# A change to a kernel

A Trainium2 kernel in Tile for eight cores. Each change is traced through the code before it is run; then its result is given, and at the end why.

## The inputs

From the reference program:

~~~python
D_MODEL = 2048
BATCH = 1
SEQ = 256
DEPTH = 1
CHUNK = 64
MIX_WIDTH = D_MODEL
RET_HEADS = 4
RET_DIM = MIX_WIDTH // 2 // RET_HEADS
RET_WIDTH = RET_HEADS * RET_DIM
ATT_Q_HEADS = 16
ATT_KV_HEADS = 2
ATT_GROUP = ATT_Q_HEADS // ATT_KV_HEADS
ATT_DIM = (MIX_WIDTH - RET_WIDTH) // ATT_Q_HEADS
ATT_WIDTH = ATT_Q_HEADS * ATT_DIM
ATT_KV_WIDTH = ATT_KV_HEADS * ATT_DIM
WINDOW = 128
WINDOW_CHUNKS = WINDOW // CHUNK
D_FF = 5632
CONV_WIDTH = 3
RET_ROT_BASE = 10000.0
EPS = 1e-6
IN_WIDTH = 4 * RET_WIDTH + ATT_WIDTH + 2 * ATT_KV_WIDTH
N_MOD = 6
kernel_name = "hybrid_retention_swa_convglu_adaln"
_drawn_inputs = setup_float32
def setup_float32(seed: int = 0) -> dict:
    key = jax.random.key(0)
    ks = jax.random.split(key, 20)
    f32 = jnp.float32
    n = lambda k, shape, s: jax.random.normal(k, shape, f32) * s
    return {
        "x": n(ks[0], (BATCH, SEQ, D_MODEL), 1.0),
        "c": n(ks[1], (BATCH, D_MODEL), 1.0),
        "w_ada": n(ks[2], (DEPTH, D_MODEL, N_MOD * D_MODEL), 0.5 * D_MODEL ** -0.5),
        "b_ada": n(ks[3], (DEPTH, N_MOD * D_MODEL), 0.02),
        "g_mix": 1.0 + n(ks[4], (DEPTH, D_MODEL), 0.05),
        "w_in": n(ks[5], (DEPTH, D_MODEL, IN_WIDTH), D_MODEL ** -0.5),
        "b_in": n(ks[6], (DEPTH, IN_WIDTH), 0.02),
        "sinks": n(ks[7], (DEPTH, ATT_Q_HEADS), 1.0),
        "w_out": n(ks[8], (DEPTH, MIX_WIDTH, D_MODEL), MIX_WIDTH ** -0.5),
        "g_ffn": 1.0 + n(ks[9], (DEPTH, D_MODEL), 0.05),
        "w_up": n(ks[10], (DEPTH, D_MODEL, 2 * D_FF), D_MODEL ** -0.5),
        "w_conv": n(ks[11], (DEPTH, CONV_WIDTH, D_FF), CONV_WIDTH ** -0.5),
        "b_conv": n(ks[12], (DEPTH, D_FF), 0.02),
        "w_down": n(ks[13], (DEPTH, D_FF, D_MODEL), D_FF ** -0.5),
        "w_final_ada": n(ks[14], (D_MODEL, 2 * D_MODEL), 0.5 * D_MODEL ** -0.5),
        "b_final_ada": n(ks[15], (2 * D_MODEL,), 0.02),
        "g_final": 1.0 + n(ks[16], (D_MODEL,), 0.05),
    }
def setup_float32(seed=0):
    import zlib
    import numpy as np
    out = dict(_drawn_inputs(seed))
    spreads = {}
    factors = {'g_mix': 4.289, 'b_in': 6.597, 'sinks': 8.0, 'g_ffn': 3.695, 'b_conv': 8.0}
    for name, (base, spread) in spreads.items():
        noise = np.random.default_rng([zlib.crc32(name.encode()), seed]).standard_normal(out[name].shape)
        drawn = base * np.exp(spread * noise) if base else spread * noise
        out[name] = __import__('jax').numpy.asarray(drawn.astype(out[name].dtype))
    for name, factor in factors.items():
        out[name] = (out[name] * factor).astype(out[name].dtype)
    return out
def setup_inputs():
    return {k: jnp.asarray(v).astype(jnp.bfloat16) for k, v in setup_float32(0).items()}
~~~

## The kernel

This version passes the check below. Parts that the changes do not touch are left out, as marked.

~~~python
import numpy as np
import ml_dtypes
import concourse.bass as bass
import concourse.tile as tile
from concourse import mybir
F32 = mybir.dt.float32
BF = mybir.dt.bfloat16
AF = mybir.ActivationFunctionType
ALU = mybir.AluOpType
AX = mybir.AxisListType
EIGHT = ("core_a", "core_b", "hbm")
EPS = 1e-6
def input_shard_spec():
    return {
        "x": (None, None, EIGHT),
        "g_mix": (None, EIGHT),
        "g_ffn": (None, EIGHT),
        "g_final": (EIGHT,),
        "w_out": (None, None, EIGHT),
        "w_conv": (None, None, EIGHT),
        "b_conv": (None, EIGHT),
        "w_down": (None, EIGHT, None),
    }
def _tables():
# ... lines 25 to 30 left out
    D = np.zeros((8, 128, 3, 128), np.float32)
# ... lines 32 to 50 left out
def kernel(tc, ins, outs):
    nc = tc.nc
    G = [list(range(8))]
    out = outs[0]
    T = _tables()
# ... lines 56 to 58 left out
    dt_idb = nc.inline_tensor(T["idb"], name="t_idb")
# ... lines 60 to 62 left out
    j = pid // 2
    with tc.sbuf_pool(name="sb", bufs=1) as sb, tc.sbuf_pool(name="wk", bufs=2) as wk, tc.sbuf_pool(
        name="adw", bufs=24
    ) as adw, tc.psum_pool(name="ps", bufs=1) as ps:
        def bank(shape, name, dt, tag, bufs):
            t = ps.tile([128, 512 * (4 // mybir.dt.size(dt))], dt, name=name, tag=tag, bufs=bufs)
            n = int(np.prod(shape[1:]))
            v = t[0 : shape[0], 0:n]
            return v if len(shape) == 2 else v.rearrange("p (a b) -> p a b", a=shape[1])
        def acc(shape, name, dt=F32):
            return bank(shape, name, dt, "acc", 6)
        def ms(shape, name, dt=F32):
            return bank(shape, name, dt, "ms", 2)
        cT = sb.tile([128, 16], BF, name="cT")
        nc.sync.dma_start(out=cT[:], in_=ins["c"][0, :].rearrange("(p k) -> p k", p=128))
        xo = sb.tile([128, 2, 256], BF, name="xo")
        nc.sync.dma_start(out=xo[:], in_=ins["x"][0].rearrange("(h p) c -> p h c", p=128))
        idb = sb.tile([128, 128], BF, name="idb")
        nc.scalar.dma_start(out=idb[:], in_=dt_idb[:, :])
        vrow = sb.tile([65, 2560], BF, name="vrow")
        voff = {}
        cur = {0: 0, 32: 0, 64: 0}
        def vload(name, src, n, a=None, pr=0):
            o = cur[pr]
            voff[name] = (pr, o)
            dst = vrow[pr : pr + 1, o : o + n]
            if a is not None:
                dst = dst.rearrange("o (a b) -> o a b", a=a)
            nc.gpsimd.dma_start(out=dst, in_=src)
            cur[pr] += n
        own = 256 * pid
        vload("b_ada", ins["b_ada"][0:1, :].rearrange("o (a b) -> o a b", a=6)[:, :, bass.ds(own, 256)], 1536, 6)
        vload("g_mix", ins["g_mix"][0:1, :], 256)
        off = [256 * j + 1024 * p2, 4096 + 256 * j - 2048 * p2, 5120 - p2 * (2048 - 256 * j)]
        for s in range(3):
            vload(f"b_in{s}", ins["b_in"][0:1, bass.ds(off[s], 256)], 256)
        vload("g_ffn", ins["g_ffn"][0:1, :], 256, pr=64)
        vload("w_conv", ins["w_conv"][0:1].rearrange("o k f -> o (k f)"), 2112, pr=32)
        vload("b_conv", ins["b_conv"][0:1, :], 704, pr=64)
        vload("g_fin", ins["g_final"][:].rearrange("(o f) -> o f", o=1), 256, pr=64)
        vload(
            "b_fin",
            ins["b_final_ada"][:].rearrange("(o a b) -> o a b", o=1, a=2)[:, :, bass.ds(own, 256)],
            512,
            2,
            64,
        )
        sinkr = sb.tile([1, 4], BF, name="sinkr")
        nc.gpsimd.dma_start(out=sinkr[:], in_=ins["sinks"][0:1, bass.ds(4 * j, 4)])
        wada = ins["w_ada"][0].rearrange("(p k) n -> p k n", p=128)
        wfin = ins["w_final_ada"].rearrange("(p k) n -> p k n", p=128)
        def ada_load(m):
            tiles = []
            for q in range(4):
                t = adw.tile([128, 4, 256], BF, name=f"ada{m}_{q}", tag="w2k")
                if m < 6:
                    src = wada[:, 4 * q : 4 * q + 4, bass.ds(m * 2048 + own, 256)]
                else:
                    src = wfin[:, 4 * q : 4 * q + 4, bass.ds((m - 6) * 2048 + own, 256)]
                nc.sync.dma_start(out=t[:], in_=src)
                tiles.append(t)
            return tiles
        adaw = {}
        adaw[1] = ada_load(1)
        adaw[0] = ada_load(0)
        idf = sb.tile([128, 128], F32, name="idf")
        nc.scalar.dma_start(out=idf[:], in_=dt_idf[:, :])
        rot = sb.tile([128, 2, 256], F32, name="rot")
        Dt = sb.tile([128, 3, 128], F32, name="Dt")
        sel = sb.tile([128, 128], BF, name="sel")
        win = {}
        def win_load(s):
            for q in range(4):
                t = adw.tile([128, 4, 256], BF, name=f"win{s}_{q}", tag="w2k")
                src = ins["w_in"][0].rearrange("(k p) n -> p k n", p=128)[:, 4 * q : 4 * q + 4, bass.ds(off[s], 256)]
                nc.sync.dma_start(out=t[:], in_=src)
                win[s, q] = t
        win_load(0)
        nc.sync.dma_start(out=rot[:], in_=dt_rot[:, :, :])
        win_load(1)
        nc.sync.dma_start(out=Dt[:], in_=dt_D[bass.ds(pid, 1)].rearrange("o p b t -> p (o b) t"))
        nc.sync.dma_start(out=sel[:], in_=dt_sel[bass.ds(pid, 1)].rearrange("o p t -> p (o t)"))
        win_load(2)
        wout = []
        for q in range(4):
            t = adw.tile([128, 4, 256], BF, name=f"wout{q}", tag="w2k")
            nc.sync.dma_start(out=t[:], in_=ins["w_out"][0].rearrange("(k p) n -> p k n", p=128)[:, 4 * q : 4 * q + 4, :])
            wout.append(t)
        adaw[2] = ada_load(2)
        adaw[4] = ada_load(4)
        adaw[3] = ada_load(3)
        GW = [384, 320]
        G0 = [0, 384]
        wup = {}
        wtail = sb.tile([128, 16, 128], BF, name="wtail")
        wupv = ins["w_up"][0].rearrange("(k p) n -> p k n", p=128)
        for g in range(2):
            for q in range(8):
                t = sb.tile([128, 2, 2, GW[g]], BF, name=f"wup{g}_{q}")
                for ab in range(2):
                    nc.sync.dma_start(
                        out=t[:, :, ab, :],
                        in_=wupv[:, 2 * q : 2 * q + 2, bass.ds(5632 * ab + G0[g] + 704 * pid, GW[g])],
                    )
                wup[g, q] = t
                if g == 1:
                    nc.gpsimd.tensor_copy(
                        out=wtail[:, 2 * q : 2 * q + 2, :].rearrange("p k (a f) -> p k a f", a=2), in_=t[:, :, :, 256:320]
                    )
        KT = [128] * 5 + [64]
        wdn = {}
        for k in range(6):
            for hh in range(2):
                t = adw.tile([128, 4, 256], BF, name=f"wdn{k}_{hh}", tag="w2k")
                v = t[0 : KT[k]].rearrange("p a b -> p (a b)")
                nc.sync.dma_start(out=v, in_=ins["w_down"][0, 128 * k : 128 * k + KT[k], 1024 * hh : 1024 * hh + 1024])
                wdn[k, hh] = v
        adaw[5] = ada_load(5)
        adaw[7] = ada_load(7)
        adaw[6] = ada_load(6)
        onesf = sb.tile([128, 128], F32, name="onesf")
        nc.vector.memset(onesf[:], 1.0)
        halff = sb.tile([128, 128], F32, name="halff")
        nc.vector.memset(halff[:], 0.5)
        negh = sb.tile([128, 1], F32, name="negh")
        nc.vector.memset(negh[:], -0.5)
        oneb = sb.tile([128, 1], BF, name="oneb")
        nc.vector.memset(oneb[:], 1.0)
        cth = sb.tile([128, 16], F32, name="cth")
        nc.scalar.activation(cth[:], cT[:], AF.Tanh, scale=0.5)
        cact2 = sb.tile([128, 16], F32, name="cact2")
        nc.vector.scalar_tensor_tensor(out=cact2[:], in0=cth[:], scalar=1.0, in1=cT[:], op0=ALU.add, op1=ALU.mult)
        cact = sb.tile([128, 16], BF, name="cact")
        nc.vector.tensor_scalar(out=cact[:], in0=cact2[:], scalar1=0.5, scalar2=None, op0=ALU.mult)
        sq1 = wk.tile([128, 256], BF, name="sq1", tag="sq1")
        ss1 = sb.tile([128, 2], F32, name="ss1")
        for h in range(2):
            nc.scalar.activation(sq1[:], xo[:, h, :], AF.Square, accum_out=ss1[:, h : h + 1])
        xT = sb.tile([128, 2, 256], BF, name="xT")
# ... lines 202 to 206 left out
        vcol = sb.tile([128, 64], F32, name="vcol")
# ... lines 208 to 210 left out
        pcol = {pr: acc([128, 20], f"pcol{pr}") for pr in base}
        def col(src, n=128):
            pr, src_ap = src
            c = ccur[pr]
            lc = c - base[pr]
            nc.tensor.matmul(pcol[pr][0:n, lc : lc + 1], src_ap, oneb[pr : pr + 1, 0:1], start=True, stop=True)
            ccur[pr] += 1
            return c
        def vsl(name, o, n=128):
            pr, v = voff[name]
            return pr, vrow[pr : pr + 1, v + o : v + o + n]
        def colcopy(pr, c0, c1):
            nc.vector.tensor_copy(out=vcol[:, c0:c1], in_=pcol[pr][:, c0 - base[pr] : c1 - base[pr]])
        C = {}
# ... lines 225 to 247 left out
        for pr, c in ((32, C["w_conv", 0, 0]), (32, C["w_conv", 1, 0]), (32, C["w_conv", 2, 0]), (64, C["b_conv", 0])):
# ... lines 249 to 252 left out
        onesrow = sb.tile([1, 128], BF, name="onesrow")
        nc.vector.memset(onesrow[:], 1.0)
        nc.tensor.matmul(psk[:], onesrow[:], sinkr[:], start=True, stop=True)
        sinkc = sb.tile([128, 4], F32, name="sinkc")
        nsink = sb.tile([128, 4], F32, name="nsink")
        nc.vector.tensor_copy(out=sinkc[:], in_=psk[:])
        nc.vector.tensor_scalar(out=nsink[:], in0=psk[:], scalar1=-1.0, scalar2=None, op0=ALU.mult)
        mod = sb.tile([128, 16], F32, name="mod")
        def ada(m):
            pm = ms([128, 2], f"pm{m}")
            for ct in range(2):
                for k in range(16):
                    nc.tensor.matmul(
                        pm[:, ct : ct + 1],
                        adaw[m][k // 4][:, k % 4, 128 * ct : 128 * ct + 128],
# ... lines 268 to 270 left out
                    )
            c0 = C["b_ada", m, 0]
            nc.vector.tensor_tensor(out=mod[:, 2 * m : 2 * m + 2], in0=pm[:], in1=vcol[:, c0 : c0 + 2], op=ALU.add)
        def gscale(m, gname):
            t = sb.tile([128, 2], F32, name=f"gs{m}")
            c0 = C[gname, 0]
            nc.vector.scalar_tensor_tensor(
                out=t[:], in0=mod[:, 2 * m : 2 * m + 2], scalar=1.0, in1=vcol[:, c0 : c0 + 2], op0=ALU.add, op1=ALU.mult
            )
            return t
        W = 132
        def allgather(src, shape, name, dt=BF, rep="R p c f -> S p R c f"):
            if len(shape) == 4 or shape[2] > 8:
                n = int(np.prod(shape[1:]))
                dst = sb.tile([128, 8 * 2 * W], BF, name=name, tag="ag", bufs=6)[:, 0:n]
                if len(shape) == 4:
                    dst = dst.rearrange("p (r c f) -> p r c f", r=8, c=2)
                else:
                    dst = dst.rearrange("p (r c) -> p r c", r=8)
            else:
                dst = sb.tile(shape, dt, name=name)
            with tc.collective(replica_groups=G, shared_outs=[dst[:]], sems=1) as cc:
                (r,) = cc.sems
                inc = cc.remote_dma_broadcast_einops(dst[:], src, remote_sem=r, repeat=rep)
                cc.wait_inc(r, inc, acquire=[dst[:]])
            return dst
        def msggather(msg, name):
            dst = sb.tile([128, 8 * 2 * W], BF, name=name, tag="ag", bufs=6)
            d32 = dst[:].bitcast(F32).rearrange("p (r c) -> p r c", r=8)
            with tc.collective(replica_groups=G, shared_outs=[d32], sems=1) as cc:
                (r,) = cc.sems
                inc = cc.remote_dma_broadcast_einops(
                    d32, msg[:].rearrange("p c f -> p (c f)").bitcast(F32), remote_sem=r, repeat="R p c -> S p R c"
                )
                cc.wait_inc(r, inc, acquire=[d32])
            return dst[:].rearrange("p (r c f) -> p r c f", r=8, c=2)
        def rstd_bcast(ssum, name, lhs, scale, dst=None):
            v = wk.tile([128, 1], F32, name=f"rv_{name}", tag="rv")
            nc.vector.tensor_scalar(out=v[:], in0=ssum, scalar1=scale, scalar2=EPS, op0=ALU.mult, op1=ALU.add)
            r = sb.tile([128, 1], F32, name=f"rr_{name}")
            nc.gpsimd.tensor_tensor(out=r[:], in0=v[:], in1=negh[:], op=ALU.pow)
            if lhs is None:
                return r
            d = wk.tile([128, 128], F32, name=f"rd_{name}", tag="rd")
            nc.vector.tensor_scalar(out=d[:], in0=idf[:], scalar1=r[:], scalar2=None, op0=ALU.mult)
            pb = ms([128, 128], f"pb_{name}")
            nc.tensor.matmul(pb[:], lhs[:], d[:], start=True, stop=True)
            if dst is None:
                dst = wk.tile([128, 128], F32, name=f"rb_{name}", tag="rb")
            nc.scalar.copy(out=dst[:], in_=pb[:])
            return dst
        ada(1)
        gs1 = gscale(1, "g_mix")
        ada(0)
        m1 = []
        for h in range(2):
            t = sb.tile([128, 2, W], BF, name=f"msg1_{h}")
            nc.vector.memset(t[:, :, 128:W], 0.0)
            for ct in range(2):
                nc.vector.tensor_scalar(
                    out=t[:, ct, 0:128], in0=xT[:, ct, 128 * h : 128 * h + 128], scalar1=gs1[:, ct : ct + 1], scalar2=None, op0=ALU.mult
                )
            if h == 0:
                nc.vector.tensor_copy(out=t[:, :, 128], in_=mod[:, 0:2])
            nc.vector.tensor_copy(out=t[:, 0, 130:132].bitcast(F32), in_=ss1[:, h : h + 1])
            m1.append(msggather(t, f"m1all{h}"))
        def sumsq(mall, name):
            s = wk.tile([128, 1], F32, name=f"sm_{name}", tag="sm")
            nc.vector.tensor_reduce(out=s[:], in_=mall[:, :, 0, 130:132].bitcast(F32).rearrange("p r o -> p (r o)"), axis=AX.X, op=ALU.add)
            return s
        rb1 = []
        for h in range(2):
            t = sb.tile([128, 128], F32, name=f"rb1_{h}")
            rstd_bcast(sumsq(m1[h], f"1{h}")[:], f"1{h}", onesf, 1.0 / 2048, dst=t)
            rb1.append(t)
        bias1 = sb.tile([128, 6], F32, name="bias1")
        def proj(s, h):
            p = acc([128, 2, W], f"pj{s}{h}")
            N = 129 if h == 0 else 128
            for o in range(2):
                for k in range(16):
                    w = win[s, k // 4]
                    if s == 0:
                        l = w[:, k % 4, :].rearrange("p (c two) -> p two c", two=2)[:, o, :]
                    else:
                        l = w[:, k % 4, 128 * o : 128 * o + 128]
                    nc.tensor.matmul(p[:, o, 0:N], l, m1[h][:, k // 2, k % 2, 0:N], start=k == 0, stop=k == 15)
            if h == 0:
                c0 = C["b_in", s, 0]
                nc.vector.tensor_tensor(out=bias1[:, 2 * s : 2 * s + 2], in0=p[:, :, 128], in1=vcol[:, c0 : c0 + 2], op=ALU.add)
            return p
        def rb_b(rb, n):
            return rb[:].unsqueeze(1).to_broadcast([128, n, 128])
        rq = sb.tile([128, 2, 256], BF, name="rq")
        def seg0(h):
            p = proj(0, h)
            t = wk.tile([128, 2, 128], F32, name=f"s0t{h}", tag="s0t")
            nc.vector.tensor_tensor(out=t[:], in0=p[:, :, 0:128], in1=rb_b(rb1[h], 2), op=ALU.mult)
            tok = slice(128 * h, 128 * h + 128)
            u = wk.tile([128, 4, 128], F32, name=f"s0u{h}", tag="s0u")
            for i, (a, b) in enumerate([(0, 0), (1, 1), (0, 1), (1, 0)]):
                nc.vector.scalar_tensor_tensor(
                    out=u[:, i, :], in0=t[:, a, :], scalar=bias1[:, a : a + 1], in1=rot[:, b, tok], op0=ALU.add, op1=ALU.mult
                )
            nc.vector.tensor_tensor(out=rq[:, 0, tok], in0=u[:, 0, :], in1=u[:, 1, :], op=ALU.subtract)
            nc.gpsimd.tensor_tensor(out=rq[:, 1, tok], in0=u[:, 2, :], in1=u[:, 3, :], op=ALU.add)
            return allgather(rq[:, :, tok], [128, 8, 2, 128], f"qall{h}")
        qall = [seg0(0), seg0(1)]
        s1t = sb.tile([128, 2, 256], BF, name="s1t")
        s2t = sb.tile([128, 2, 320], BF, name="s2t")
        nc.vector.memset(s2t[:, :, 0:64], 0.0)
        def seg12(s, h):
            p = proj(s, h)
            t = wk.tile([128, 2, 128], F32, name=f"s{s}t{h}", tag="s0t")
            nc.vector.tensor_tensor(out=t[:], in0=p[:, :, 0:128], in1=rb_b(rb1[h], 2), op=ALU.mult)
            for ct in range(2):
                dst = s1t[:, ct, 128 * h : 128 * h + 128] if s == 1 else s2t[:, ct, 64 + 128 * h : 192 + 128 * h]
                nc.scalar.activation(dst, t[:, ct, :], AF.Identity, bias=bias1[:, 2 * s + ct : 2 * s + ct + 1])
        seg12(1, 0)
        seg12(1, 1)
# ... lines 391 to 396 left out
        vn = sb.tile([128, 2, 256], BF, name="vn")
        kd = sb.tile([128, 320], BF, name="kd")
        mixs = []
        qsel = sb.tile([128, 2, 256], BF, name="qsel")
        kr = rq
        def mixer(h):
            tok = slice(128 * h, 128 * h + 128)
            both = sb.tile([128, 2, 2, 128], BF, name=f"both{h}")
# ... lines 405 to 412 left out
            vw = wk.tile([128, 2, 64], BF, name=f"vw{h}", tag="vw")
            nc.vector.tensor_copy(out=vw[:], in_=pv[:])
            S = [acc([128, 2, 128], f"S{h}{hb}") for hb in range(2)]
# ... lines 416 to 426 left out
            mx = wk.tile([128, 2, 2], F32, name=f"mx{h}", tag="mx")
# ... lines 428 to 432 left out
            ngm = wk.tile([128, 4], F32, name=f"ngm{h}", tag="ngm")
            nc.vector.scalar_tensor_tensor(out=ngm[:], in0=mxf, scalar=-0.125, in1=nsink[:], op0=ALU.mult, op1=ALU.min)
            P = wk.tile([128, 4, 128], BF, name=f"P{h}", tag="P")
            den = wk.tile([128, 4], F32, name=f"den{h}", tag="den")
# ... lines 437 to 440 left out
            es = wk.tile([128, 4], F32, name=f"es{h}", tag="es")
# ... lines 442 to 444 left out
            rden = wk.tile([128, 4], F32, name=f"rden{h}", tag="rden")
# ... lines 446 to 450 left out
            PT = wk.tile([128, 4, 128], BF, name=f"PT{h}", tag="PT")
# ... lines 452 to 478 left out
            ST = wk.tile([128, 2, 128], BF, name=f"ST{h}", tag="ST")
            b0 = blocks[0][1]
            nc.vector.tensor_tensor(out=ST[:, 0:nb, :], in0=pst[:], in1=Dt[:, b0 : b0 + nb, :], op=ALU.mult)
            pro = acc([128, 2, 128], f"pro{h}")
            for ct in range(2):
                for i, (sblk, _) in enumerate(blocks):
                    nc.tensor.matmul(
                        pro[:, ct, :], vn[:, sblk, 128 * ct : 128 * ct + 128], ST[:, i, :], start=i == 0, stop=i == nb - 1
                    )
            sq = wk.tile([128, 2, 128], BF, name=f"rsq{h}", tag="rsq")
            nc.scalar.activation(sq[:], pro[:], AF.Square)
            pss = ms([128, 1], f"pss{h}")
            for ct in range(2):
                nc.tensor.matmul(pss[:], sq[:, ct, :], oneb[:], start=ct == 0, stop=ct == 1)
            rb = rstd_bcast(pss[:], f"ro{h}", halff, 1.0 / 256)
            g = s2t[:, :, 64 + 128 * h : 192 + 128 * h]
            tg = wk.tile([128, 2, 128], BF, name=f"tg{h}", tag="tg")
            nc.scalar.activation(tg[:], g, AF.Tanh, scale=0.5)
            gg = wk.tile([128, 2, 128], F32, name=f"gg{h}", tag="gg")
            nc.vector.scalar_tensor_tensor(out=gg[:], in0=tg[:], scalar=1.0, in1=g, op0=ALU.add, op1=ALU.mult)
            nc.vector.tensor_tensor(out=gg[:], in0=gg[:], in1=rb_b(rb, 2), op=ALU.mult)
            nc.vector.tensor_tensor(out=both[:, 1], in0=pro[:], in1=gg[:], op=ALU.mult)
            mine = sb.tile([128, 2, 128], BF, name=f"mixm{h}")
            nc.vector.tensor_copy(out=mine[:], in_=both[:, bass.ds(p2, 1)].rearrange("p o c t -> p (o c) t"))
            return allgather(mine[:], [128, 8, 2, 128], f"mixall{h}")
        x2 = sb.tile([128, 2, 256], F32, name="x2")
        m2 = [None, None]
        def outproj(h, mixall):
            tok = slice(128 * h, 128 * h + 128)
            p = acc([128, 2, 128], f"pw{h}")
            order = [(R, ct) for R in range(8) for ct in range(2)]
            for o in range(2):
                for i, (R, ct) in enumerate(order):
                    k = (R // 2) * 2 + ct + (0 if R % 2 else 8)
                    nc.tensor.matmul(
                        p[:, o, :], wout[k // 4][:, k % 4, 128 * o : 128 * o + 128], mixall[:, R, ct, :], start=i == 0, stop=i == 15
                    )
            msg = sb.tile([128, 2, W], BF, name=f"msg2_{h}")
            nc.vector.memset(msg[:, :, 128:W], 0.0)
            sq = wk.tile([128, 2, 128], BF, name=f"sq2{h}", tag="rsq")
            for ct in range(2):
                nc.vector.scalar_tensor_tensor(
                    out=x2[:, ct, tok], in0=p[:, ct, :], scalar=mod[:, 4 + ct : 5 + ct], in1=xT[:, ct, tok], op0=ALU.mult, op1=ALU.add
                )
                nc.vector.tensor_scalar(out=msg[:, ct, 0:128], in0=x2[:, ct, tok], scalar1=gs2[:, ct : ct + 1], scalar2=None, op0=ALU.mult)
            nc.scalar.activation(sq[:], x2[:, :, tok], AF.Square)
            pss = ms([128, 1], f"pss2{h}")
            for ct in range(2):
                nc.tensor.matmul(pss[:], sq[:, ct, :], oneb[:], start=ct == 0, stop=ct == 1)
            if h == 0:
                nc.vector.tensor_copy(out=msg[:, :, 128], in_=mod[:, 6:8])
            nc.vector.tensor_copy(out=msg[:, 0, 130:132].bitcast(F32), in_=pss[:])
            m2[h] = msggather(msg, f"m2all{h}")
        mixA = mixer(0)
        mixB = mixer(1)
        outproj(0, mixA)
        outproj(1, mixB)
        abuf = sb.tile([128, 6, 258], BF, name="abuf")
        glu = sb.tile([128, 6, 256], BF, name="glu")
        biasu = sb.tile([128, 12], F32, name="biasu")
        cst = sb.tile([128, 6], F32, name="cst")
        wsum = sb.tile([128, 6], F32, name="wsum")
        cw = [C["w_conv", k, 0] for k in range(3)]
        nc.vector.tensor_tensor(out=wsum[:], in0=vcol[:, cw[0] : cw[0] + 6], in1=vcol[:, cw[1] : cw[1] + 6], op=ALU.add)
        nc.vector.tensor_tensor(out=wsum[:], in0=wsum[:], in1=vcol[:, cw[2] : cw[2] + 6], op=ALU.add)
        rb2 = []
        def wupg(h, g):
            N = 129 if h == 0 else 128
            tok = slice(128 * h, 128 * h + 128)
            pa = acc([128, 3, W], f"pa{h}{g}")
            nb = 3 if g == 0 else 2
            pb = acc([128, 3, W], f"pbb{h}{g}")
            for i in range(3):
                for k in range(16):
                    w = wup[g, k // 2]
                    l = w[:, k % 2, 0, 128 * i : 128 * i + 128] if (g == 0 or i < 2) else wtail[:, k, :]
                    nc.tensor.matmul(pa[:, i, 0:N], l, m2[h][:, k // 2, k % 2, 0:N], start=k == 0, stop=k == 15)
                if i < nb:
                    for k in range(16):
                        w = wup[g, k // 2]
                        nc.tensor.matmul(
                            pb[:, i, 0:N], w[:, k % 2, 1, 128 * i : 128 * i + 128], m2[h][:, k // 2, k % 2, 0:N], start=k == 0, stop=k == 15
                        )
            f0 = 3 * g
            if h == 0:
                nc.vector.tensor_copy(out=biasu[:, f0 : f0 + nb], in_=pa[:, 0:nb, 128])
                nc.vector.tensor_copy(out=biasu[:, 6 + f0 : 6 + f0 + nb], in_=pb[:, 0:nb, 128])
                if g == 1:
                    nc.vector.tensor_copy(out=biasu[0:64, 5:6], in_=pa[0:64, 2, 128:129])
                    nc.vector.tensor_copy(out=biasu[0:64, 11:12], in_=pa[64:128, 2, 128:129])
                for (pr, fs) in ([(128, slice(f0, f0 + 3))] if g == 0 else [(128, slice(3, 5)), (64, slice(5, 6))]):
                    cb = C["b_conv", 0]
                    nc.vector.tensor_tensor(out=cst[0:pr, fs], in0=biasu[0:pr, fs], in1=wsum[0:pr, fs], op=ALU.mult)
                    nc.vector.tensor_tensor(
                        out=cst[0:pr, fs], in0=cst[0:pr, fs], in1=vcol[0:pr, cb + fs.start : cb + fs.stop], op=ALU.add
                    )
                    for z in range(2):
# ... lines 576 to 579 left out
            bb = wk.tile([128, 3, 128], F32, name=f"bb{h}{g}", tag="bb")
# ... lines 581 to 586 left out
            cv = wk.tile([128, 3, 128], F32, name=f"cv{h}{g}", tag="cv")
            th = wk.tile([128, 3, 128], BF, name=f"th{h}{g}", tag="th")
            for i in range(3):
# ... lines 590 to 599 left out
                for k in (1, 0):
                    nc.vector.scalar_tensor_tensor(
# ... lines 602 to 605 left out
                        op0=ALU.mult,
                        op1=ALU.add,
                    )
                nc.scalar.activation(th[0:pr, i, :], cv[0:pr, i, :], AF.Tanh, scale=0.5)
                nc.vector.scalar_tensor_tensor(
                    out=cv[0:pr, i, :], in0=bb[0:pr, i, :], scalar=biasu[0:pr, 6 + f : 7 + f], in1=cv[0:pr, i, :], op0=ALU.add, op1=ALU.mult
                )
                nc.vector.scalar_tensor_tensor(
                    out=glu[0:pr, f, tok], in0=th[0:pr, i, :], scalar=1.0, in1=cv[0:pr, i, :], op0=ALU.add, op1=ALU.mult
                )
        def wdown(h):
            tok = slice(128 * h, 128 * h + 128)
            part = sb.tile([128, 8 * 2 * W], BF, name=f"part{h}", tag="ag", bufs=6)[:, 0:2048].rearrange(
                "p (o t) -> p o t", o=16
            )
            for qd in range(4):
                p = acc([128, 4, 128], f"pd{h}{qd}")
                for i in range(4):
                    o = 4 * qd + i
                    for k in range(6):
                        nc.tensor.matmul(
                            p[:, i, :], wdn[k, o // 8][:, 128 * (o % 8) : 128 * (o % 8) + 128], glu[0 : KT[k], k, tok], start=k == 0, stop=k == 5
                        )
                if qd % 2 == 0:
                    nc.vector.tensor_copy(out=part[:, 4 * qd : 4 * qd + 4, :], in_=p[:])
                else:
                    nc.scalar.copy(out=part[:, 4 * qd : 4 * qd + 4, :], in_=p[:])
            red = sb.tile([128, 2, 128], BF, name=f"red{h}")
            with tc.collective(replica_groups=G, shared_outs=[red[:]], shared_ins=[part[:]], sems=1) as cc:
                (r,) = cc.sems
                inc = cc.remote_dma_broadcast_einops(
                    red[:], part[:], remote_sem=r, reduce="R p (S c) t -> S p c t", op=ALU.add
                )
                cc.wait_inc(r, inc, acquire=[red[:]], acquire_for_writing=[part[:]])
            return red
        hg = sb.tile([128, 2], F32, name="hg")
        fsb = sb.tile([128, 256], F32, name="fsb")
        def final(h, red, gs3):
            tok = slice(128 * h, 128 * h + 128)
            x3 = wk.tile([128, 2, 128], F32, name=f"x3{h}", tag="x3")
            x3s = wk.tile([128, 2, 128], BF, name=f"x3s{h}", tag="x3s")
            sq = wk.tile([128, 2, 128], BF, name=f"sq3{h}", tag="rsq")
            for ct in range(2):
                nc.vector.scalar_tensor_tensor(
                    out=x3[:, ct, :], in0=red[:, ct, :], scalar=hg[:, ct : ct + 1], in1=x2[:, ct, tok], op0=ALU.mult, op1=ALU.add
                )
            nc.scalar.activation(sq[:], x3[:], AF.Square)
            pss = ms([128, 1], f"pss3{h}")
            for ct in range(2):
                nc.tensor.matmul(pss[:], sq[:, ct, :], oneb[:], start=ct == 0, stop=ct == 1)
            ss = wk.tile([128, 1], F32, name=f"ss3{h}", tag="ss3")
            nc.vector.tensor_copy(out=ss[:], in_=pss[:])
            ssall = allgather(ss[:], [128, 8, 1], f"ssall{h}", F32, "R p c -> S p R c")
            pt = ms([128, 256], f"pt3{h}", BF)
            for ct in range(2):
                nc.vector.tensor_scalar(out=x3s[:, ct, :], in0=x3[:, ct, :], scalar1=gs3[:, ct : ct + 1], scalar2=None, op0=ALU.mult)
                nc.tensor.transpose(pt[:, 128 * ct : 128 * ct + 128], x3s[:, ct, :], idb[:])
            sm = wk.tile([128, 1], F32, name=f"sm3{h}", tag="sm")
            nc.vector.tensor_reduce(out=sm[:], in_=ssall[:].rearrange("p r o -> p (r o)"), axis=AX.X, op=ALU.add)
            r = rstd_bcast(sm[:], f"3{h}", None, 1.0 / 2048)
            y = sb.tile([128, 256], BF, name=f"y{h}")
            nc.vector.scalar_tensor_tensor(out=y[:], in0=pt[:], scalar=r[:], in1=fsb[:], op0=ALU.mult, op1=ALU.add)
            yall = allgather(y[:], [128, 8, 256], f"yall{h}", BF, "R p c -> S p R c")
            with tc.If(pid == 0):
                nc.sync.dma_start(out=out[0, tok, :], in_=yall[:].rearrange("p r c -> p (r c)"))
        for h in range(2):
            t = sb.tile([128, 128], F32, name=f"rb2_{h}")
            rstd_bcast(sumsq(m2[h], f"2{h}")[:], f"2{h}", onesf, 1.0 / 2048, dst=t)
            rb2.append(t)
            wupg(h, 0)
            wupg(h, 1)
        ada(5)
        ada(7)
        ada(6)
        nc.vector.tensor_scalar(out=hg[:], in0=mod[:, 10:12], scalar1=0.5, scalar2=None, op0=ALU.mult)
        gs3 = gscale(7, "g_fin")
        pf = ms([128, 256], "pf")
        for ct in range(2):
            d = wk.tile([128, 128], F32, name=f"fd{ct}", tag="rd")
            nc.vector.tensor_scalar(out=d[:], in0=idf[:], scalar1=mod[:, 12 + ct : 13 + ct], scalar2=None, op0=ALU.mult)
            nc.tensor.matmul(pf[:, 128 * ct : 128 * ct + 128], onesf[:], d[:], start=True, stop=True)
        nc.vector.tensor_copy(out=fsb[:], in_=pf[:])
        redA = wdown(0)
        redB = wdown(1)
        final(0, redA, gs3)
        final(1, redB, gs3)
~~~

## The check

Each version is built for the chip and then run in the instruction-level simulator with its race detector on. The run must end, and the outputs must be finite and agree with the reference within bounds. A version can fail by a data race, a semaphore race, a deadlock, NaN or inf, wrong values, a read of memory that it has not written, or a refusal by the build. The simulator fills memory that was never written with NaN and refuses most reads of bytes that still belong to an earlier tile. Tile gives a tile its slot at its first write; tiles of one tag take their slots in the order in which the code first writes them, while other ready work may be reordered; a deadlock over slots is found when the kernel is built.

## Change 1, to the kernel above

~~~diff
--- before.py
+++ after.py
@@ -1,3 +1,4 @@
+import contextlib
 import numpy as np
 import ml_dtypes
 import concourse.bass as bass
@@ -82,20 +83,20 @@
         vrow = sb.tile([65, 2560], BF, name="vrow")
         voff = {}
         cur = {0: 0, 32: 0, 64: 0}
-        def vload(name, src, n, a=None, pr=0):
+        def vload(name, src, n, a=None, pr=0, eng=None):
             o = cur[pr]
             voff[name] = (pr, o)
             dst = vrow[pr : pr + 1, o : o + n]
             if a is not None:
                 dst = dst.rearrange("o (a b) -> o a b", a=a)
-            nc.gpsimd.dma_start(out=dst, in_=src)
+            (eng or nc.gpsimd).dma_start(out=dst, in_=src)
             cur[pr] += n
         own = 256 * pid
-        vload("b_ada", ins["b_ada"][0:1, :].rearrange("o (a b) -> o a b", a=6)[:, :, bass.ds(own, 256)], 1536, 6)
-        vload("g_mix", ins["g_mix"][0:1, :], 256)
+        vload("b_ada", ins["b_ada"][0:1, :].rearrange("o (a b) -> o a b", a=6)[:, :, bass.ds(own, 256)], 1536, 6, eng=nc.scalar)
+        vload("g_mix", ins["g_mix"][0:1, :], 256, eng=nc.scalar)
         off = [256 * j + 1024 * p2, 4096 + 256 * j - 2048 * p2, 5120 - p2 * (2048 - 256 * j)]
         for s in range(3):
-            vload(f"b_in{s}", ins["b_in"][0:1, bass.ds(off[s], 256)], 256)
+            vload(f"b_in{s}", ins["b_in"][0:1, bass.ds(off[s], 256)], 256, eng=nc.scalar)
         vload("g_ffn", ins["g_ffn"][0:1, :], 256, pr=64)
         vload("w_conv", ins["w_conv"][0:1].rearrange("o k f -> o (k f)"), 2112, pr=32)
         vload("b_conv", ins["b_conv"][0:1, :], 704, pr=64)
@@ -165,17 +166,15 @@
                         in_=wupv[:, 2 * q : 2 * q + 2, bass.ds(5632 * ab + G0[g] + 704 * pid, GW[g])],
                     )
                 wup[g, q] = t
-                if g == 1:
-                    nc.gpsimd.tensor_copy(
-                        out=wtail[:, 2 * q : 2 * q + 2, :].rearrange("p k (a f) -> p k a f", a=2), in_=t[:, :, :, 256:320]
-                    )
         KT = [128] * 5 + [64]
         wdn = {}
         for k in range(6):
             for hh in range(2):
                 t = adw.tile([128, 4, 256], BF, name=f"wdn{k}_{hh}", tag="w2k")
-                v = t[0 : KT[k]].rearrange("p a b -> p (a b)")
-                nc.sync.dma_start(out=v, in_=ins["w_down"][0, 128 * k : 128 * k + KT[k], 1024 * hh : 1024 * hh + 1024])
+                v = t[:].rearrange("p a b -> p (a b)")
+                if k == 5:
+                    nc.vector.memset(v[64:128], 0.0)
+                nc.sync.dma_start(out=v[0 : KT[k]], in_=ins["w_down"][0, 128 * k : 128 * k + KT[k], 1024 * hh : 1024 * hh + 1024])
                 wdn[k, hh] = v
         adaw[5] = ada_load(5)
         adaw[7] = ada_load(7)
@@ -279,31 +278,23 @@
             )
             return t
         W = 132
-        def allgather(src, shape, name, dt=BF, rep="R p c f -> S p R c f"):
-            if len(shape) == 4 or shape[2] > 8:
-                n = int(np.prod(shape[1:]))
-                dst = sb.tile([128, 8 * 2 * W], BF, name=name, tag="ag", bufs=6)[:, 0:n]
-                if len(shape) == 4:
-                    dst = dst.rearrange("p (r c f) -> p r c f", r=8, c=2)
-                else:
-                    dst = dst.rearrange("p (r c) -> p r c", r=8)
-            else:
-                dst = sb.tile(shape, dt, name=name)
-            with tc.collective(replica_groups=G, shared_outs=[dst[:]], sems=1) as cc:
-                (r,) = cc.sems
-                inc = cc.remote_dma_broadcast_einops(dst[:], src, remote_sem=r, repeat=rep)
-                cc.wait_inc(r, inc, acquire=[dst[:]])
+        def agbuf(name):
+            return sb.tile([128, 8 * 2 * W], BF, name=name, tag="ag", bufs=8)
+        def gather(dst, src, rep="R p c -> S p R c"):
+            r = sems.pop(0)
+            inc = cc.remote_dma_broadcast_einops(dst, src, remote_sem=r, repeat=rep)
+            cc.wait_inc(r, inc, acquire=[dst])
+        def msggather(msg, buf):
+            gather(buf[:].bitcast(F32).rearrange("p (r c) -> p r c", r=8), msg[:].rearrange("p c f -> p (c f)").bitcast(F32))
+            return buf[:].rearrange("p (r c f) -> p r c f", r=8, c=2)
+        def halfgather(src, buf):
+            dst = buf[:, 0:2048].rearrange("p (r c f) -> p r c f", r=8, c=2)
+            gather(dst, src, "R p c f -> S p R c f")
             return dst
-        def msggather(msg, name):
-            dst = sb.tile([128, 8 * 2 * W], BF, name=name, tag="ag", bufs=6)
-            d32 = dst[:].bitcast(F32).rearrange("p (r c) -> p r c", r=8)
-            with tc.collective(replica_groups=G, shared_outs=[d32], sems=1) as cc:
-                (r,) = cc.sems
-                inc = cc.remote_dma_broadcast_einops(
-                    d32, msg[:].rearrange("p c f -> p (c f)").bitcast(F32), remote_sem=r, repeat="R p c -> S p R c"
-                )
-                cc.wait_inc(r, inc, acquire=[d32])
-            return dst[:].rearrange("p (r c f) -> p r c f", r=8, c=2)
+        bufs1 = [agbuf(f"ag{i}") for i in range(8)]
+        stack = contextlib.ExitStack()
+        cc = stack.enter_context(tc.collective(replica_groups=G, shared_outs=[t[:] for t in bufs1], sems=8))
+        sems = list(cc.sems)
         def rstd_bcast(ssum, name, lhs, scale, dst=None):
             v = wk.tile([128, 1], F32, name=f"rv_{name}", tag="rv")
             nc.vector.tensor_scalar(out=v[:], in0=ssum, scalar1=scale, scalar2=EPS, op0=ALU.mult, op1=ALU.add)
@@ -333,7 +324,7 @@
             if h == 0:
                 nc.vector.tensor_copy(out=t[:, :, 128], in_=mod[:, 0:2])
             nc.vector.tensor_copy(out=t[:, 0, 130:132].bitcast(F32), in_=ss1[:, h : h + 1])
-            m1.append(msggather(t, f"m1all{h}"))
+            m1.append(msggather(t, bufs1[h]))
         def sumsq(mall, name):
             s = wk.tile([128, 1], F32, name=f"sm_{name}", tag="sm")
             nc.vector.tensor_reduce(out=s[:], in_=mall[:, :, 0, 130:132].bitcast(F32).rearrange("p r o -> p (r o)"), axis=AX.X, op=ALU.add)
@@ -374,7 +365,7 @@
                 )
             nc.vector.tensor_tensor(out=rq[:, 0, tok], in0=u[:, 0, :], in1=u[:, 1, :], op=ALU.subtract)
             nc.gpsimd.tensor_tensor(out=rq[:, 1, tok], in0=u[:, 2, :], in1=u[:, 3, :], op=ALU.add)
-            return allgather(rq[:, :, tok], [128, 8, 2, 128], f"qall{h}")
+            return halfgather(rq[:, :, tok], bufs1[2 + h])
         qall = [seg0(0), seg0(1)]
         s1t = sb.tile([128, 2, 256], BF, name="s1t")
         s2t = sb.tile([128, 2, 320], BF, name="s2t")
@@ -500,7 +491,7 @@
             nc.vector.tensor_tensor(out=both[:, 1], in0=pro[:], in1=gg[:], op=ALU.mult)
             mine = sb.tile([128, 2, 128], BF, name=f"mixm{h}")
             nc.vector.tensor_copy(out=mine[:], in_=both[:, bass.ds(p2, 1)].rearrange("p o c t -> p (o c) t"))
-            return allgather(mine[:], [128, 8, 2, 128], f"mixall{h}")
+            return halfgather(mine[:], bufs1[4 + h])
         x2 = sb.tile([128, 2, 256], F32, name="x2")
         m2 = [None, None]
         def outproj(h, mixall):
@@ -528,13 +519,15 @@
             if h == 0:
                 nc.vector.tensor_copy(out=msg[:, :, 128], in_=mod[:, 6:8])
             nc.vector.tensor_copy(out=msg[:, 0, 130:132].bitcast(F32), in_=pss[:])
-            m2[h] = msggather(msg, f"m2all{h}")
+            m2[h] = msggather(msg, bufs1[6 + h])
         mixA = mixer(0)
         mixB = mixer(1)
         outproj(0, mixA)
         outproj(1, mixB)
+        stack.close()
         abuf = sb.tile([128, 6, 258], BF, name="abuf")
         glu = sb.tile([128, 6, 256], BF, name="glu")
+        nc.vector.memset(glu[64:128, 5, :], 0.0)
         biasu = sb.tile([128, 12], F32, name="biasu")
         cst = sb.tile([128, 6], F32, name="cst")
         wsum = sb.tile([128, 6], F32, name="wsum")
@@ -542,9 +535,21 @@
         nc.vector.tensor_tensor(out=wsum[:], in0=vcol[:, cw[0] : cw[0] + 6], in1=vcol[:, cw[1] : cw[1] + 6], op=ALU.add)
         nc.vector.tensor_tensor(out=wsum[:], in0=wsum[:], in1=vcol[:, cw[2] : cw[2] + 6], op=ALU.add)
         rb2 = []
+        hg = sb.tile([128, 2], F32, name="hg")
+        def late_views():
+            part = [agbuf(f"part{h}")[:, 0:2048].rearrange("p (s f) -> p s f", s=8) for h in range(2)]
+            yall = [agbuf(f"yall{h}")[:, 0:2048].rearrange("p (r c) -> p r c", r=8) for h in range(2)]
+            red = [agbuf(f"red{h}")[:, 0:2048].rearrange("p (r f) -> p r f", r=8) for h in range(2)]
+            ssa = [sb.tile([128, 8, 1], F32, name=f"ssa{h}") for h in range(2)]
+            return part, yall, red, ssa
         def wupg(h, g):
             N = 129 if h == 0 else 128
             tok = slice(128 * h, 128 * h + 128)
+            if h == 0 and g == 1:
+                for q in range(8):
+                    nc.vector.tensor_copy(
+                        out=wtail[:, 2 * q : 2 * q + 2, :].rearrange("p k (a f) -> p k a f", a=2), in_=wup[1, q][:, :, :, 256:320]
+                    )
             pa = acc([128, 3, W], f"pa{h}{g}")
             nb = 3 if g == 0 else 2
             pb = acc([128, 3, W], f"pbb{h}{g}")
@@ -615,30 +620,25 @@
                 )
         def wdown(h):
             tok = slice(128 * h, 128 * h + 128)
-            part = sb.tile([128, 8 * 2 * W], BF, name=f"part{h}", tag="ag", bufs=6)[:, 0:2048].rearrange(
-                "p (o t) -> p o t", o=16
-            )
             for qd in range(4):
                 p = acc([128, 4, 128], f"pd{h}{qd}")
                 for i in range(4):
                     o = 4 * qd + i
                     for k in range(6):
                         nc.tensor.matmul(
-                            p[:, i, :], wdn[k, o // 8][:, 128 * (o % 8) : 128 * (o % 8) + 128], glu[0 : KT[k], k, tok], start=k == 0, stop=k == 5
+                            p[:, i, :], wdn[k, o // 8][:, 128 * (o % 8) : 128 * (o % 8) + 128], glu[:, k, tok], start=k == 0, stop=k == 5
                         )
                 if qd % 2 == 0:
-                    nc.vector.tensor_copy(out=part[:, 4 * qd : 4 * qd + 4, :], in_=p[:])
+                    nc.vector.tensor_copy(out=part[h][:, 2 * qd : 2 * qd + 2, :].rearrange("p s (c t) -> p (s c) t", c=2), in_=p[:])
                 else:
-                    nc.scalar.copy(out=part[:, 4 * qd : 4 * qd + 4, :], in_=p[:])
-            red = sb.tile([128, 2, 128], BF, name=f"red{h}")
-            with tc.collective(replica_groups=G, shared_outs=[red[:]], shared_ins=[part[:]], sems=1) as cc:
-                (r,) = cc.sems
-                inc = cc.remote_dma_broadcast_einops(
-                    red[:], part[:], remote_sem=r, reduce="R p (S c) t -> S p c t", op=ALU.add
-                )
-                cc.wait_inc(r, inc, acquire=[red[:]], acquire_for_writing=[part[:]])
-            return red
-        hg = sb.tile([128, 2], F32, name="hg")
+                    nc.scalar.copy(out=part[h][:, 2 * qd : 2 * qd + 2, :].rearrange("p s (c t) -> p (s c) t", c=2), in_=p[:])
+            r = sems.pop(0)
+            inc = cc.remote_dma_broadcast_einops(red[h], part[h], remote_sem=r, rearrange="R p S f -> S p R f")
+            cc.wait_inc(r, inc, acquire=[red[h]])
+            pr = acc([128, 2, 128], f"pr{h}")
+            for R in range(8):
+                nc.tensor.matmul(pr.rearrange("p c t -> p (c t)"), idb[:], red[h][:, R, :], start=R == 0, stop=R == 7)
+            return pr
         fsb = sb.tile([128, 256], F32, name="fsb")
         def final(h, red, gs3):
             tok = slice(128 * h, 128 * h + 128)
@@ -655,7 +655,8 @@
                 nc.tensor.matmul(pss[:], sq[:, ct, :], oneb[:], start=ct == 0, stop=ct == 1)
             ss = wk.tile([128, 1], F32, name=f"ss3{h}", tag="ss3")
             nc.vector.tensor_copy(out=ss[:], in_=pss[:])
-            ssall = allgather(ss[:], [128, 8, 1], f"ssall{h}", F32, "R p c -> S p R c")
+            ssall = ssa[h]
+            gather(ssall[:], ss[:])
             pt = ms([128, 256], f"pt3{h}", BF)
             for ct in range(2):
                 nc.vector.tensor_scalar(out=x3s[:, ct, :], in0=x3[:, ct, :], scalar1=gs3[:, ct : ct + 1], scalar2=None, op0=ALU.mult)
@@ -665,9 +666,9 @@
             r = rstd_bcast(sm[:], f"3{h}", None, 1.0 / 2048)
             y = sb.tile([128, 256], BF, name=f"y{h}")
             nc.vector.scalar_tensor_tensor(out=y[:], in0=pt[:], scalar=r[:], in1=fsb[:], op0=ALU.mult, op1=ALU.add)
-            yall = allgather(y[:], [128, 8, 256], f"yall{h}", BF, "R p c -> S p R c")
+            gather(yall[h], y[:])
             with tc.If(pid == 0):
-                nc.sync.dma_start(out=out[0, tok, :], in_=yall[:].rearrange("p r c -> p (r c)"))
+                nc.sync.dma_start(out=out[0, tok, :], in_=yall[h].rearrange("p r c -> p (r c)"))
         for h in range(2):
             t = sb.tile([128, 128], F32, name=f"rb2_{h}")
             rstd_bcast(sumsq(m2[h], f"2{h}")[:], f"2{h}", onesf, 1.0 / 2048, dst=t)
@@ -685,7 +686,15 @@
             nc.vector.tensor_scalar(out=d[:], in0=idf[:], scalar1=mod[:, 12 + ct : 13 + ct], scalar2=None, op0=ALU.mult)
             nc.tensor.matmul(pf[:, 128 * ct : 128 * ct + 128], onesf[:], d[:], start=True, stop=True)
         nc.vector.tensor_copy(out=fsb[:], in_=pf[:])
+        part, yall, red, ssa = late_views()
+        cc = stack.enter_context(
+            tc.collective(
+                replica_groups=G, shared_outs=[*yall, *red, *[t[:] for t in ssa]], sems=6
+            )
+        )
+        sems = list(cc.sems)
         redA = wdown(0)
         redB = wdown(1)
         final(0, redA, gs3)
         final(1, redB, gs3)
+        stack.close()
~~~

### Trace

1. The hunks in order.
 - `import contextlib`.
 - `vload` gains `eng`; b_ada, g_mix and b_in0..2 move to the scalar queue.
 - The `nc.gpsimd.tensor_copy` into `wtail` is removed from the load loop.
 - For `k == 5`, `v` spans 128 rows, with a memset of `v[64:128]`.
 - `allgather` and the old `msggather` give way to `agbuf` (tag "ag", bufs=8), `gather`, `msggather`, `halfgather`, and one collective with 8 semaphores over `bufs1`.
 - seg0, mixer and outproj use `bufs1[2+h]`, `[4+h]`, `[6+h]`.
 - `stack.close()` after outproj; memset of `glu[64:128, 5, :]`.
 - `hg` moves up; `late_views` is new; the `wtail` copies move into `wupg(0,1)` on vector.
 - `wdown` exchanges `part` into `red` and sums by eight identity matmuls into an acc bank.
 - `final` uses `ssa[h]` and `yall[h]`; a second collective has 6 semaphores.

2. vload on the scalar queue. Destinations are row 0 of `vrow`: b_ada 0..1535, g_mix 1536..1791, b_in 1792..2559, total 2560, exactly the width. Plain bf16 copies, no cast, so HWDGE may issue them; the Trainium skill (DMA page) ties only cast and accumulate to GpSimd. The dynamic `bass.ds` source offset was already used on sync DMAs. Closed by `o : o + n`.

3. wdn k=5. `t` is [128,4,256], so `v` is [128,1024]. The memset covers rows 64..127 and the DMA covers `v[0 : KT[k]]`, rows 0..63: disjoint partitions, whole tile written. Start partition 64 is a quadrant start. For k<5 the DMA writes all 128 rows. Does the memset as first write disturb slot order? Tag w2k has 24 slots. Order of tiles: ada1, ada0 (8), win (12, total 20), wout (24), ada2, ada4, ada3 (36), wdn (48), ada5, ada7, ada6 (60). wdn5_0 is tile 47 (1-based), needing the release of 23 of the earlier tiles.

4. Could that vector memset block the vector queue? It is written in the code before cact, ss1, and everything vector does for mod and outproj. wdn5_0 takes a slot only after earlier users release. If vector were held in program order at this memset, the earlier tiles' readers would need vector work that comes later: a cycle. The stated rule is that tiles of one tag are first written in code order, while other ready work may be reordered. The sync queue's w2k DMAs have the same shape: ada2's DMA waits on ada1's release, and nothing else on sync before is needed. For the vector memset, the instruction is not ready for want of a slot, so other ready vector instructions are placed ahead by the scheduler, whose heap allocates slots or emits wait conditions. Tile page wording "allocate slots from free pool or emit wait conditions" fits. Under the given rule the memset is scheduled after earlier users release a slot, leaving the earlier vector work free. Order within the tag: wdn4_1 DMA, wdn5_0 memset, wdn5_0 DMA, wdn5_1 memset: unchanged by tile.
 The tiles after it, ada5 and on (49..60), wait on releases of earlier tiles; of these, ada2, ada4, ada3 are read by `ada(2)`, `ada(4)`, `ada(3)` in omitted lines before outproj's end, and no reader depends on wdn5.

5. gpsimd copy removal. `wtail` was written during loading; now `wupg(0,1)` copies q=0..7 from `wup[1, q]`, columns 256:320 of 320, into `wtail[:, 2q:2q+2, :]` seen as [128,2,2,64]. All 16 k are covered before the `i == 2` matmuls read `wtail[:, k, :]`. For h=1 the tile persists. `wup` is a bufs=1 tile of distinct name, still live. Source and destination patterns are both [128,2,2,64]. Closed.

6. The "ag" tag. Eight `agbuf` tiles, then `late_views` takes part0, part1, yall0, yall1, red0, red1: six more, wrapping onto slots of ag0..ag5. Growth is two slots of 2112·2 = 4224 bytes, 8448 bytes per partition. Removed: `red` 2×512 bytes; `ssa` equals the old ssall. Net about 7.25 KiB. The total cannot be formed since sb tiles in left-out lines exist, but an estimate: w2k 24×2048 = 49152; wup 8×(4·384+4·320)·2 = 45056; wtail 4096; vrow 5120; ag 33792; Dt 1536, rot 2048, x2 2048, abuf 3096, glu 3072, both 2048, msg 4×528, others well under 20 KiB; wk 2×(s0t 1024, s0u 2048, gg 1024, bb 1536, cv 1536, th 768, and so on) near 30 KiB. The sum is near 195 KiB at most, under about 208 KiB. The w2k figure checks as 4·256·2 = 2048 bytes, so 48 KiB; wup 44 KiB; ag 33 KiB: 125 KiB plus roughly 70. No tight limit appears.

7. First collective: shapes and writers. `shared_outs=[t[:] for t in bufs1]` declares whole tiles of 2112 elements; the first "write" of each ag tile is the collective's entry or the remote DMA. Gathers pop semaphores: m1 two, qall two, mixall two, m2 two: 8 of 8. `msggather` writes 1056 fp32 as 8×132; msg is 264 bf16 = 132 fp32. Equal. `halfgather` writes 2048 of the 2112 elements and acquires `dst` only; readers use only those views. `gather` names `cc` and `sems`, closure variables of `kernel`; rebound before the second phase. `cc` was not shadowed elsewhere in printed lines.

8. Does any ordinary work read these while the collective is open? m1 is read through `bufs1[h]` views after `wait_inc` with `acquire=[dst]`, where dst is a fp32 bitcast of the same bytes; the former code did the same acquire but left the `with` at once. Here compute runs inside the open block. Nothing printed says that a collective block must hold only its own calls; the Trainium skill does not say. The closing line for data order is `cc.wait_inc(r, inc, acquire=[dst])`, one semaphore per gather, so no increment of one gather can meet another's wait.

9. Can a remote write reach a peer's buffer before the peer is ready? Within phase one each buffer is written once, and entry declares all eight as shared outputs, so one ready handshake covers them. In phase two the entry covers yall, red and ssa. Slots: part0=ag0 (m1 h0), part1=ag1, yall0=ag2, yall1=ag3 (qall), red0=ag4, red1=ag5 (mixall), if release order follows. Their last readers are in proj, mixer and outproj, all local; a peer's write to red needs the local ready signal, which depends on those releases through shared_outs. `part` is absent from shared_outs and shared_ins.

10. Is `part` safe? It is written by vector and scalar copies (local), read by the remote DMA as a source, and never rewritten; before, `acquire_for_writing=[part[:]]` let it be reused. The msg tiles and `rq` also serve as sources without shared_ins. But `kr = rq` is reused: in the passing code the rq source had no shared_ins either, with its read tracked as an ordinary DMA read of `src`. The send from part becomes a read tracked likewise. No later tile takes part's slots: 14 tiles in all.

11. Slot order deadlock. First writes: part0 is written by `wdown(0)` copies; part1 by `wdown(1)` copies. In creation order the tag has part0, part1, yall0, yall1, red0, red1. By first write in code order: the collective's entry may count for yall and red first, then part0, then part1. With eight slots and all of ag0..ag5 released before wdown, slots free are at least six either way. ag6, ag7 (m2) last read by wupg(1,1), also before wdown. Even needing those, they are done by local work; no cycle. Closed by bufs=8 against 8 live then 6.

12. wdown arithmetic. acc bank [128,4,128] fp32 is 512 columns, one bank. qd=0: o 0..3, part rows s=0,1, viewed `p (s c) t` as 4×128; s=o//2, c=o%2. qd=3: s=6,7. Source slice s goes to core S, which holds 256 columns 256·S, matching x's sharding. `part[h][:, 2qd:2qd+2, :]` is [128,2,256], rearranged (c t) with c=2: legal. Matmul k=5 uses 128 rows: wdn rows 64..127 zero, glu rows 64..127 of slot 5 zero by memset; glu writes for f=5 use `0:pr` with pr=64 (partly left out), so they stay zero. k<5 full.

13. The exchange. `rearrange="R p S f -> S p R f"` uses a source [128,8,256] and output [128,8,256]. The passing gather used `repeat="R p c -> S p R c"`, and the reduce form `reduce=`. Whether the builder takes `rearrange` in this form is not shown; names S and R swap in size 8, a plain all-to-all. Pieces are 512 bytes.

14. Summation. `pr` is acc [128,2,128], rearranged back to [128,256], fp32, one bank; `idb` is bf16 identity, `red` bf16: product `idb.T @ red` = red, accumulated over R=0..7 with start at 0, stop at 7, a single group. `final` reads `red[:, ct, :]` from PSUM as in0 with SBUF in1: one PSUM tensor input. Slots of acc: 6; pr0 is held through final(0), pr1 through final(1); wdown(1)'s four pd tiles rotate. Order pd00..pd03, pr0, pd10..pd13, pr1: pd13 takes slot of pd03... tile 7 needs tile 1, tile 10 needs tile 4; pr1 is number 10. No pr0 reuse. Fine.

15. Second collective counts: red 2, then per final: ss 1, y 1: total 6. `sems=6`. ssa dst [128,8,1] fp32 with ss [128,1], "R p c -> S p R c". yall dst [128,8,256] bf16 with y [128,256]. `stack.close()` leaves the stack reusable for the second enter_context. The `tc.If(pid == 0)` sits inside an open collective; yall is acquired on all cores beforehand. A yall buffer is not rewritten.

16. Precision: partials were bf16 before and summed by DMA; now an fp32 sum of bf16 partials, no worse. `hg` is assigned before `final`; `part`, `red` names in `wdown` resolve to kernel's late variables, while `final` takes `red` as a parameter.

17. Weighing. No printed line leaves an unwritten read, a slot cycle or a missing wait. The riskiest new access is the peers' writes into `red` on slots of earlier gathers, closed by `shared_outs=[*yall, *red, ...]` with `acquire=[red[h]]`. Remaining risks are the builder's view of compute inside an open collective, and the vector memset of a late w2k tile. Forecast: it passes.

Verdict before the run: it passes the check (chance of passing: 66 in 100).

### Result

The version passed the check.

## Why change 1 passed

A near version failed with a data race:

~~~text
concourse.bass_interp.WorkerRaceCondition: Worker process crashed during simulation: 1 (exit code 1), 2 (exit code 1), 3 (exit code 1), 5 (exit code 1), 6 (exit code 1), 7 (exit code 1), 8 (exit code 1)
Worker 1 raised bass_rust.RaceCondition: Multi-core race on part0_1806: prior op issued by core 0, current op issued by core 3 (detected on core 0)
READ(part0_1806) without proper synchronization with prior op WRITE(part0_1806) which is core 0 Activation instruction #69, but this READ is only synchronized with core 0 Activation instructions through #42.
[cut]
~~~

From that version to this one:

~~~diff
--- before.py
+++ after.py
@@ -538,7 +538,7 @@
         hg = sb.tile([128, 2], F32, name="hg")
         def late_views():
-            part = [agbuf(f"part{h}")[:, 0:2048].rearrange("p (o t) -> p o t", o=16) for h in range(2)]
+            part = [agbuf(f"part{h}")[:, 0:2048].rearrange("p (s f) -> p s f", s=8) for h in range(2)]
             yall = [agbuf(f"yall{h}")[:, 0:2048].rearrange("p (r c) -> p r c", r=8) for h in range(2)]
-            red = [sb.tile([128, 2, 128], BF, name=f"red{h}") for h in range(2)]
+            red = [agbuf(f"red{h}")[:, 0:2048].rearrange("p (r f) -> p r f", r=8) for h in range(2)]
             ssa = [sb.tile([128, 8, 1], F32, name=f"ssa{h}") for h in range(2)]
             return part, yall, red, ssa
@@ -630,13 +630,14 @@
                         )
                 if qd % 2 == 0:
-                    nc.vector.tensor_copy(out=part[h][:, 4 * qd : 4 * qd + 4, :], in_=p[:])
+                    nc.vector.tensor_copy(out=part[h][:, 2 * qd : 2 * qd + 2, :].rearrange("p s (c t) -> p (s c) t", c=2), in_=p[:])
                 else:
-                    nc.scalar.copy(out=part[h][:, 4 * qd : 4 * qd + 4, :], in_=p[:])
+                    nc.scalar.copy(out=part[h][:, 2 * qd : 2 * qd + 2, :].rearrange("p s (c t) -> p (s c) t", c=2), in_=p[:])
             r = sems.pop(0)
-            inc = cc.remote_dma_broadcast_einops(
-                red[h][:], part[h], remote_sem=r, reduce="R p (S c) t -> S p c t", op=ALU.add
-            )
-            cc.wait_inc(r, inc, acquire=[red[h][:]], acquire_for_writing=[part[h]])
-            return red[h]
+            inc = cc.remote_dma_broadcast_einops(red[h], part[h], remote_sem=r, rearrange="R p S f -> S p R f")
+            cc.wait_inc(r, inc, acquire=[red[h]])
+            pr = acc([128, 2, 128], f"pr{h}")
+            for R in range(8):
+                nc.tensor.matmul(pr.rearrange("p c t -> p (c t)"), idb[:], red[h][:, R, :], start=R == 0, stop=R == 7)
+            return pr
         fsb = sb.tile([128, 256], F32, name="fsb")
         def final(h, red, gs3):
@@ -689,5 +690,5 @@
         cc = stack.enter_context(
             tc.collective(
-                replica_groups=G, shared_outs=[*yall, *[t[:] for t in red], *[t[:] for t in ssa]], shared_ins=part, sems=6
+                replica_groups=G, shared_outs=[*yall, *red, *[t[:] for t in ssa]], sems=6
             )
         )
~~~

The place most easily broken is `part`. With the second collective opened before `wdown`, its ready handshake comes before `part` is written.

In the near version `reduce=` is a read: every receiver pulls its slice from all 8 cores' sources. A peer's pull is therefore ordered only by what entry announced for `shared_ins=part`, and the copies into `part` come later. The message shows this: core 3's READ of `part0_1806` is synchronized with core 0's Activation only through #42, while the WRITE is Activation #69, one of the two `nc.scalar.copy` writes (`qd` 1 and 3) into `part[0]`, the only Activation writes to that tile. In the kernel before the change, `wdown` filled `part` first and only then entered its own collective.

Now `rearrange="R p S f -> S p R f"` pushes. Each core reads its own `part`, an ordinary local dependency. The only remote operand is `red`, listed in `shared_outs`; nothing local touches it between entry and arrival, and the identity matmuls wait through `acquire=[red[h]]`. The sum moved to those eight matmuls.

The deciding rule, that `reduce=` pulls and `rearrange=` pushes, is a settled tool fact; the message agrees. The simulator pass settles nothing about the chip.

The trace in hindsight. The forecast was right. Steps 9 and 10 decided it: `red` is covered by `shared_outs`, and `part` is "written by vector and scalar copies (local), read by the remote DMA as a source". Neither step said that `rearrange=` pushes while `reduce=` pulls, so the main risk was closed without its reason.

Step 11 is false: "ag6, ag7 (m2) last read by wupg(1,1)"; ag6 is `m2[0]`, last read by `wupg(0, 1)`. Step 14 is false: "pd13 takes slot of pd03"; pd13 is tile 9 of 6 slots and follows tile 3, pd02; pr1 follows pd03. Step 9's slot list (part0=ag0, part1=ag1, yall0=ag2 and so on) is false too: it follows the order of the `tile()` calls, while a slot is given at the first write, and `part1` is first written in `wdown(1)`, after the collective's entry and after the push into `red[0]`. The verdict does not rest on that list, since six tiles fit in eight slots in any order.

The result settles that `rearrange=` builds, that compute inside the open collective is accepted, and that the wdn memset causes no deadlock. Step 4 rested partly on left-out lines; step 6's space sum was an estimate.

To carry over. When several exchanges are merged under one collective entered early, check for each whether it pushes or pulls: a source that peers pull with `reduce=` must be written before a signal that those peers wait for, here the entry that announces it, whereas a pushed source needs only local order and a destination ready at entry.
